# A change to a kernel

A Trainium2 kernel in Tile. Each change is traced through the code before it is run; then its result is given, and at the end why.

## The inputs

From the reference program:

~~~python
D_MODEL = 1024
BATCH = 1
SEQ = 1024
DEPTH = 1
HEAD_DIM = 64
HEADS_PER_GROUP = 4
DILATED_GROUPS = ((128, 1), (512, 4), (2048, 16))
N_GROUPS = len(DILATED_GROUPS)
N_ATTN_HEADS = N_GROUPS * HEADS_PER_GROUP
ATTN_WIDTH = N_ATTN_HEADS * HEAD_DIM
ATTN_OUT_WIDTH = HEADS_PER_GROUP * HEAD_DIM
ROT_DIM = HEAD_DIM // 4
ROPE_THETA = 500000.0
BLOCK = 128
POOL_WINDOWS = (2, 4, 8, 16)
POOL_GROUP_WIDTH = 128
POOL_WIDTH = len(POOL_WINDOWS) * POOL_GROUP_WIDTH
N_BRANCHES = 2
IN_WIDTH = 3 * ATTN_WIDTH + POOL_WIDTH + N_BRANCHES * D_MODEL
D_FF = 2816
RMS_EPS = 1e-6
kernel_name = "hybrid_dilated_attn_pool_macaron_block"
_drawn_inputs = setup_inputs
def setup_inputs(seed: int = 0) -> dict:
    key = jax.random.key(seed)
    ks = jax.random.split(key, 20)
    f32 = jnp.float32
    def nrm(k, shape, fan_in):
        return jax.random.normal(k, shape, f32) * (fan_in ** -0.5)
    def gain(k, shape):
        return 1.0 + 0.02 * jax.random.normal(k, shape, f32)
    L = DEPTH
    return {
        "x": jax.random.normal(ks[0], (BATCH, SEQ, D_MODEL), f32),
        "ffn1_norm": gain(ks[1], (L, D_MODEL)),
        "ffn1_w1": nrm(ks[2], (L, D_MODEL, D_FF), D_MODEL),
        "ffn1_w3": nrm(ks[3], (L, D_MODEL, D_FF), D_MODEL),
        "ffn1_w2": nrm(ks[4], (L, D_FF, D_MODEL), D_FF),
        "mix_norm": gain(ks[5], (L, D_MODEL)),
        "w_in": nrm(ks[6], (L, D_MODEL, IN_WIDTH), D_MODEL),
        "w_branch_attn": nrm(ks[7], (L, ATTN_OUT_WIDTH, D_MODEL), ATTN_OUT_WIDTH),
        "w_branch_pool": nrm(ks[8], (L, POOL_WIDTH, D_MODEL), POOL_WIDTH),
        "pool_w": nrm(ks[9], (L, len(POOL_WINDOWS), POOL_GROUP_WIDTH, POOL_GROUP_WIDTH), POOL_GROUP_WIDTH),
        "pool_scale": gain(ks[10], (L, POOL_WIDTH)),
        "w_out": nrm(ks[11], (L, D_MODEL, D_MODEL), D_MODEL),
        "ffn2_norm": gain(ks[12], (L, D_MODEL)),
        "ffn2_w1": nrm(ks[13], (L, D_MODEL, D_FF), D_MODEL),
        "ffn2_w3": nrm(ks[14], (L, D_MODEL, D_FF), D_MODEL),
        "ffn2_w2": nrm(ks[15], (L, D_FF, D_MODEL), D_FF),
        "final_norm": gain(ks[16], (D_MODEL,)),
    }
def setup_inputs(seed=0):
    import zlib
    import numpy as np
    out = dict(_drawn_inputs(seed))
    spreads = {}
    factors = {'ffn1_norm': 6.117,
     'mix_norm': 5.766,
     'pool_scale': 17.093,
     'ffn2_norm': 24.269,
     'final_norm': 8.19}
    for name, (base, spread) in spreads.items():
        noise = np.random.default_rng([zlib.crc32(name.encode()), seed]).standard_normal(out[name].shape)
        drawn = base * np.exp(spread * noise) if base else spread * noise
        out[name] = __import__('jax').numpy.asarray(drawn.astype(out[name].dtype))
    for name, factor in factors.items():
        out[name] = (out[name] * factor).astype(out[name].dtype)
    return out
~~~

## The kernel

This version passes the check below. Parts that the changes do not touch are left out, as marked.

~~~python
import math
from contextlib import ExitStack
import numpy as np
import concourse.bass as bass
import concourse.tile as tile
from concourse import mybir
from concourse._compat import with_exitstack
F32 = mybir.dt.float32
F32R = mybir.dt.float32r
AF = mybir.ActivationFunctionType
OP = mybir.AluOpType
AX = mybir.AxisListType
P = 128
S = 1024
D = 1024
NT = S // P
KT = D // P
DFF = 2816
NFT = DFF // P
EPS = 1e-6
HALF = 512
# ... lines 22 to 36 left out
class Stream:
    def __init__(self, nc, pool):
        self.nc, self.pool = nc, pool
        self.pieces, self.tiles = [], {}
        self.depth = self.n_loaded = self.n_used = self.n_back = self.end = 0
    def load(self):
        while self.n_loaded < min(self.end, self.n_back + self.depth):
# ... lines 44 to 58 left out
    def get(self):
        j = self.n_used
        self.n_used += 1
        return self.tiles.pop(j)
# ... lines 63 to 65 left out
NPAIR = NFT // 2
PAIRS = [slice(j, min(j + 2, NPAIR)) for j in range(0, NPAIR, 2)]
class Product:
    def __init__(self, left, right, loads, drops, to):
        self.left, self.right, self.loads, self.drops, self.to = left, right, loads, drops, to
# ... lines 71 to 79 left out
MIX = []
# ... lines 81 to 85 left out
AHEAD = 4
# ... lines 87 to 119 left out
):
    nc = tc.nc
    ve, ac, gp, pe = nc.vector, nc.scalar, nc.gpsimd, nc.tensor
# ... lines 123 to 125 left out
    keep = ctx.enter_context(sbuf("keep", "right"))
# ... lines 127 to 131 left out
    def tmp(name):
        return keep.tile([P, 1024], F32, tag="tmp", bufs=TMP_BUFS, name=name)
    def row(name):
        return keep.tile([P, 1024], F32, tag="raw", bufs=RAW_BUFS, name=name)
    def h_tile(name):
        return keep.tile([P, D], F32, tag="h", bufs=NT, name=name)
# ... lines 138 to 150 left out
    raws = Stream(nc, keep)
    def ffn_pieces(w1, w3, w2, ahead):
        order = [(j, w, i) for j in range(NPAIR) for w in (w1, w3) for i in range(2)]
        order.sort(key=lambda o: (o[2], o[0]) if o[0] < ahead else (2,))
        spare = lambda j, i: (h_tile,) if ahead == 3 and (j, i) == (0, 1) else ()
        raws.pieces += [(w[2 * j + i], (1024,), *spare(j, i)) for j, w, i in order]
        by = w2.rearrange("(j o p) c -> o p j c", o=2, p=P)
        for m in DOWN:
            for js in PAIRS:
                for k, n in m.loads:
                    raws.pieces.append((by[k][:, js, n * HALF:(n + 1) * HALF], (js.stop - js.start, HALF)))
# ... lines 162 to 178 left out
    for m, pr in enumerate(DOWN):
        for s in range(2):
            if m > 0 and len(pr.right) > 1:
                late_o[m, s] = len(LATE)
                LATE.append(([w_o_block(kn, s) for kn in pr.right[:2]], pr.right[2], 1024))
    late_w = [dram.tile([P, 2, late[2]], F32, name=f"late_w{i}") for i, late in enumerate(LATE)]
    ffn_pieces(w1a, w3a, w2a, 3)
    blocks_of = [mix_blocks(*m) for m in MIX]
    raws.pieces += [b[0] for b in blocks_of[:AHEAD]]
    for q, b in enumerate(blocks_of):
        raws.pieces += b[1:] if q < AHEAD else b
        if 0 < q <= len(LATE):
            raws.pieces += LATE[q - 1][0]
    raws.end = len(raws.pieces)
    ffn_pieces(w1b, w3b, w2b, 2)
    inv = {}
    def squares(t, out):
        inv[t] = small.tile([P, 2], F32, tag="nst", name=f"nst_{t}")
        ac.activation(out, h[t], AF.Square, accum_out=inv[t][:, 0:1])
    def inverse(t):
        st = inv[t]
        ve.tensor_scalar(st[:, 0:1], st[:, 0:1], 1.0 / D, EPS, op0=OP.mult, op1=OP.add)
        gp.tensor_tensor(st[:, 1:2], st[:, 0:1], mhalf, op=OP.pow)
    def scaled(t, out, gain):
        ve.scalar_tensor_tensor(out, h[t], inv.pop(t)[:, 1:2], gain, op0=OP.mult, op1=OP.mult)
    def scaled_part(t, c, gain):
        ve.scalar_tensor_tensor(h[t][:, c], h[t][:, c], inv[t][:, 1:2], gain[:, c], op0=OP.mult, op1=OP.mult)
    def norm_rows(t, gain, name, alloc=row):
        y = alloc(f"hn_{name}{t}")
        squares(t, y)
        inverse(t)
# ... lines 210 to 212 left out
    LOWS, HIGHS = slice(0, HALF), slice(HALF, S)
    def sums_of_x(pool, name, order, **kw):
        return {
            s: tuple(pool.tile([P, 4, HALF], F32R, name=f"x{part}_{s}_{name}", **kw) for part in ("hi", "lo"))
            for s in order
        }
    class Sevens:
        def __init__(self, name, X, fw, fs=None):
            self.name, self.X, self.fw, self.fs = name, X, fw, fs or fw
            self.n_lo = 0
        def half_tile(self, tag, n):
            return self.fs.tile([P, HALF], F32, tag=tag, bufs=4, name=f"{tag}_{self.name}{n}")
# ... lines 225 to 231 left out
        def product(self, p, w, x, start=True):
            hi, lo = self.X[x]
            for k in range(4):
                r = slice(k * P, (k + 1) * P)
                for q, (a, b) in enumerate(three((w[:, 0, r], w[:, 1, r]), (hi[:, k, :], lo[:, k, :]))):
                    pe.matmul(p, a, b, start=(start and k == 0 and q == 0), stop=(k == 3 and q == 2),
                              skip_group_check=not start)
    ORDER = (1, 6, 2, 7, 5, 4, 3)
    class Quad:
        def __init__(self, sv, n):
            self.sv, self.n = sv, n
            self.a = []
            self.bank, self.w = {}, {}
        def get(self):
            r = raws.get()
            self.a += [r[:, :HALF], r[:, HALF:]]
        def operand(self, m, eng=None):
            if not self.a or (m not in (1, 2) and len(self.a) == 2):
                self.get()
            a11, a12 = self.a[:2]
            a21, a22 = self.a[2:] or (None, None)
            n, half_tile = self.n, self.sv.half_tile
            if m == 1:
                src = a11
            elif m == 2:
                src = a12
            elif m == 4:
                src = a22
            elif m == 6:
                self.s1 = half_tile("s", f"{n}1")
                ve.tensor_tensor(self.s1, a21, a22, op=OP.add)
                self.s2 = half_tile("s", f"{n}2")
                ve.tensor_tensor(self.s2, self.s1, a11, op=OP.subtract)
                src = self.s2
            elif m == 7:
                src = half_tile("s", f"{n}3")
                ve.tensor_tensor(src, a11, a21, op=OP.subtract)
            elif m == 5:
                src = self.s1
            else:
                src = half_tile("s", f"{n}4")
                ve.tensor_tensor(src, a12, self.s2, op=OP.subtract)
            self.w[m] = self.sv.split(src, f"{n}{m}", eng)
        def run(self, m, back=True):
            if m not in self.w:
                self.operand(m)
            w, n = self.w.pop(m), self.n
            x = {1: "b11", 2: "b21", 3: "b22", 4: "t4", 5: "t1", 6: "t2", 7: "t3"}[m]
            key = {1: "x", 2: "x", 5: "v", 3: "v"}.get(m, m)
            if m not in (2, 3):
                self.bank[key] = bank("mm" if key in ("x", "v") else "acc", f"u_{self.sv.name}{n}{m}")
            self.sv.product(self.bank[key], w, x, start=m not in (2, 3))
            if m == 3 and back:
                raws.back(2)
            return self.bank[key]
    class Rows:
        def __init__(self, X, what, src, t, tag="acc"):
            q = t % 4
            self.hi, self.lo = (v[:, :, q * P:(q + 1) * P] for v in X[what])
            p = bank(tag, f"x_{what}_{t}")
            self.p = p.rearrange("p (k q) -> p k q", k=4)
            for k in range(4):
                pe.transpose(self.p[:, k, :], src[:, k * P:(k + 1) * P], ident)
            ac.activation(self.hi, self.p, AF.Copy)
        def lower(self):
            ve.tensor_tensor(self.lo, self.p, self.hi.bitcast(F32), op=OP.subtract)
    class Entry:
        def __init__(self, sv, todo, low, more):
            self.sv, self.todo, self.low, self.more = sv, todo, low, more
            self.banks = {}
        def operand(self, i):
            if i < len(self.todo):
                self.todo[i][0].operand(self.todo[i][1], gp)
        def out(self, i):
            self.todo[i][2](self.todo[i][1], self.banks.pop(i))
        def product(self, i):
            self.banks[i] = self.todo[i][0].run(self.todo[i][1])
        def run(self, high, after, first=0):
            X = self.sv.X
            y = high(4, 1)
            for t in range(4, NT):
                i = first + 2 * (t - 4)
                k = i + 1
                self.product(i)
                if t + 1 < NT:
                    high(t + 1, 0)
                lo = self.low[t - 4]
                b11, b21, b12, b22 = lo[:, LOWS], lo[:, HIGHS], y[:, LOWS], y[:, HIGHS]
                s = Rows(X, "b22", b22, t)
                t1, t3 = b11, b21
                t2, t4 = (self.sv.half_tile("s", f"{n}_{t}") for n in ("t2", "t4"))
                ve.tensor_tensor(t1, b12, b11, op=OP.subtract)
                ve.tensor_tensor(t2, b22, t1, op=OP.subtract)
                ve.tensor_tensor(t4, t2, b21, op=OP.subtract)
                gp.tensor_tensor(t3, b22, b12, op=OP.subtract)
                s.lower()
                self.operand(i + 2)
                self.out(i)
                self.product(k)
                self.operand(k + 2)
                rs = [Rows(X, what, src, t) for what, src in (("t1", t1), ("t2", t2), ("t4", t4), ("t3", t3))]
                if t + 1 < NT:
                    y = high(t + 1, 1)
                for r in rs:
                    r.lower()
                self.out(k)
                after(t)
# ... lines 339 to 354 stand in the diff
        def b(self, m):
            self.b_out(m, self.B.run(m))
        def a_out(self, m, p):
            lows, highs = slice(0, HALF), slice(HALF, S)
            u2 = self.place(0, highs)
            if m == 1:
                ac.activation(u2, p, AF.Copy)
            elif m == 6:
                ve.tensor_tensor(u2, p, u2, op=OP.add)
            elif m == 2:
                ac.activation(self.place(0, lows), p, AF.Silu)
            elif m == 7:
                ve.tensor_tensor(self.place(1, lows), p, u2, op=OP.add)
# ... lines 368 to 378 left out
        def b_out(self, m, p):
# ... lines 380 to 389 left out
            elif m == 7:
                u[3] = self.sv.half_tile("u", f"{j}3")
                ve.tensor_tensor(u[3], p, u[2], op=OP.add)
            elif m == 5:
                c = self.sv.half_tile("u", f"{j}4")
# ... lines 395 to 405 left out
        def finish(self, place=None):
            for _ in self.parts(place):
                pass
        def parts(self, place=None):
            j, y = self.j, self.y
            lows, highs = slice(0, HALF), slice(HALF, S)
            a11, a21, a12, a22 = (y[0][:, lows], y[0][:, highs], y[1][:, lows], y[1][:, highs])
            def spill(m, src):
                nc.sync.dma_start(self.sums[m][j // 2][:, j % 2, :], src)
            both = (place or row)(f"gb_{self.sv.name}{j}")
            spill(2, a11)
            spill(3, a22)
            ve.tensor_tensor(both, y[0], y[1], op=OP.add)
            spill(4, both[:, lows])
            spill(1, both[:, highs])
            yield
            ve.tensor_tensor(a21, a21, a11, op=OP.subtract)
            ve.tensor_tensor(a12, a12, a22, op=OP.subtract)
            spill(6, a12)
            spill(5, a21)
            e = both[:, lows] if place else self.sv.half_tile("u", f"{j}5")
# ... lines 427 to 447 stand in the diff
        with tc.manual_schedule():
            items = [(w, m, out) for w, out in ((end.A, end.a_out), (end.B, end.b_out)) for m in ORDER]
            n = len(items)
            res = []
            for k, (w, m, out) in enumerate(items):
                if k + 2 < n:
                    items[k + 2][0].operand(items[k + 2][1])
                if k == 7:
                    d.load(0, tmp)
                    d.load(1, row)
                if k == n - 4:
                    d.sums_w(0)
                if k == n - 2:
                    raws.back(2)
                    d.sums_w(1)
                res.append(w.run(m, k < n - 1))
                if k == n - 1:
                    d.dp = room()
                    d.load(2)
                    d.begin(0)
                if k > 0:
                    items[k - 1][2](items[k - 1][1], res[k - 1])
            d.begin(1)
            end.b_out(ORDER[-1], res[-1])
        return d
    def spilled(name):
        return [
            [dram.tile([P, js.stop - js.start, HALF], F32, name=f"gs_{name}{m}_{js.start}") for js in PAIRS]
            for m in range(7)
        ]
    class Down:
        def __init__(self, name, sums, half_tile, pair):
            self.name, self.sums, self.half_tile = name, sums, half_tile
            self.parts = pair.parts(self.place)
            self.steps = [(m, s) for m in range(len(DOWN)) for s in range(len(PAIRS))]
            self.held, self.g, self.ops, self.banks = {}, {}, {}, {}
            self.n_lo = 0
            self.right = {}
# ... lines 486 to 490 left out
        def load(self, i, alloc=None):
            alloc = alloc or (tmp if i > 3 else lambda n: self.dp.tile([P, 1024], F32, tag="g", bufs=2, name=n))
            m, s = self.steps[i]
            g = alloc(f"g_{self.name}{i}").rearrange("p (a c) -> p a c", a=2)[:, :self.size(i)]
            nc.sync.dma_start(g, self.sums[DOWN[m].left][s])
            self.g[i] = g
        def split(self, side, srcs, n):
            hi, lo = (
                self.dp.tile([P, 2, HALF], F32R, tag=f"{side}{part}", bufs=3, name=f"{side}{part}_{self.name}{n}")
# ... lines 500 to 505 left out
            for src in srcs:
# ... lines 507 to 509 left out
                for q in range(n if eng is gp else 1):
                    o = slice(q, q + 1) if eng is gp else slice(0, n)
# ... lines 512 to 515 left out
        def sums_w(self, i):
            m, s = self.steps[i]
            pr = DOWN[m]
            for kn in pr.loads:
                self.held[kn, s] = raws.get()
# ... lines 521 to 525 left out
            for a in range(self.size(i)):
                t = self.half_tile("s", f"w{i}_{a}").rearrange("p (a c) -> p a c", a=1)
                ve.tensor_tensor(t, self.held[x, s][:, a:a + 1], self.held[y, s][:, a:a + 1], op=op)
                self.right[i].append(t)
        def begin(self, i):
# ... lines 531 to 533 left out
            w = self.split("b", self.right.pop(i), i)
            for kn in DOWN[m].drops:
                del self.held[kn, s]
            raws.back(len(DOWN[m].drops))
            self.ops[i] = (self.split("a", [self.g.pop(i)], i), w)
        def multiply(self, i, t):
            m, s = self.steps[i]
            if m not in self.banks:
                self.banks[m] = [bank(("mm", "acc")[m % 2], f"d_{self.name}{m}_{q}") for q in range(4)]
            (a, w), size = self.ops[i], self.size(i)
            ts = slice(t * P, (t + 1) * P)
            for j in range(size):
                first, last = s == 0 and j == 0, s == len(PAIRS) - 1 and j == size - 1
                for q, (l, r) in enumerate(three(tuple(v[:, j, ts] for v in a), tuple(v[:, j, :] for v in w))):
                    pe.matmul(self.banks[m][t], l, r, start=(first and q == 0), stop=(last and q == 2))
# ... lines 549 to 552 left out
        def run(self, pool, after, tick=None):
            def half_tile(tag, n):
                return pool.tile([P, HALF], F32, tag=tag, bufs=4, name=f"{tag}_{self.name}{n}")
            self.half_tile = half_tile
            n = len(self.steps)
            done = []
            for i, (m, s) in enumerate(self.steps):
                if i < n - 2:
                    for t in range(4):
                        self.multiply(i, t)
                if i == n - 1:
                    for t in range(4):
                        self.multiply(i - 1, t)
                        self.multiply(i, t)
                        self.add(m, t)
                        after(m, t)
                if done:
                    self.add(*done[0])
                    after(*done.pop(0))
                if s == len(PAIRS) - 1:
                    done = [(m, t) for t in range(4)]
                self.ops.pop(i - 1, None)
                if m == len(DOWN) - 1 and tick is None:
                    raws.depth = max(3, len(PAIRS) + 1 - s)
                if i == 1:
                    next(self.parts, None)
                if i + 3 < n:
                    self.load(i + 3)
                if i + 2 < n:
                    self.begin(i + 2)
                if i == 0:
                    next(self.parts)
                if tick is not None:
                    tick(i)
# ... lines 587 to 593 left out
    X = sums_of_x(scope.enter_context(sbuf("x1")), "f1", SUMS)
    for t in range(NT):
        h.append(h_tile(f"x{t}"))
# ... lines 597 to 599 left out
    gain_row = keep.tile([P, D], F32, tag="gain", bufs=1, name="gain_ffn1")
    square = row("square")
    columns_tile = tmp("columns")
    columns = columns_tile.rearrange("p (k c) -> p k c", k=KT)
    def load_all():
        nc.scalar.dma_start(ident, c_ident)
        load_rows(0, 1, 2, 3)
        raws.depth = 2
        raws.load()
        load_rows(4)
        raws.depth = 3
        raws.load()
        load_rows(5)
        raws.depth = 4
        raws.load()
        load_rows(6, 7)
        raws.depth = 6
        raws.load()
    def pre_run(sv, todo, first, low):
        return Entry(sv, [(*((q.A, m, q.a_out), (q.B, m, q.b_out))[k],) for q, m in todo for k in range(2)], low,
                     lambda n: first.A.operand((6, 7)[n]))
    def begin_up1():
        load_all()
        idle = bank("mm", "idle")
        def keep_on(n):
            for _ in range(n):
                pe.matmul(idle[:, :P], ones, ones, start=True, stop=True)
        def widen(b):
            k = slice(4 * b, 4 * b + 4)
            ve.tensor_copy(columns[:, k], gain1[:, k, None].to_broadcast([P, 4, P]))
        def gains(b):
            p = bank("acc", f"gain{b}")
            for k in range(4):
                pe.transpose(p[:, k * P:(k + 1) * P], columns[:, 4 * b + k], ident)
            return p
        r = {}
# ... lines 636 to 642 stand in the diff
        inverse(0)
        g = [gains(b) for b in range(2)]
# ... lines 645 to 672 stand in the diff
        squares(4, square2)
        for t in (0, 1):
            rows(t, "b21", HIGHS)
        entry.product(1)
        entry.out(0)
        entry.operand(2)
        entry.operand(3)
        inverse(4)
        r[0].lower()
        for t in (2, 3):
            rows(t, "b21", HIGHS)
            r[t - 1].lower()
        entry.product(2)
        entry.out(1)
        squares(5, square2)
        r[3].lower()
        entry.product(3)
        entry.operand(4)
        entry.out(2)
        entry.operand(5)
        entry.out(3)
        def high(t, part):
            if part == 0:
                inverse(t)
                return
            scaled(t, h[t], gain_row)
            return h[t]
        def after(t):
            if t + 2 < NT:
                squares(t + 2, square2)
            if t == 5:
# ... lines 704 to 710 stand in the diff
    def down_room(name):
        return dstack.enter_context(sbuf(f"down_{name}"))
    def room1():
        scope.close()
        X_mix.update(sums_of_x(mstack.enter_context(sbuf("xa")), "mix", ("b21", "b11")))
        return down_room("f1")
    def load_residual():
        for t in range(NT):
            h[t] = h_tile(f"h{t}")
            nc.scalar.dma_start(h[t], x[t * P:(t + 1) * P, :])
        gains_of.append(load_gain(mix_norm, "mix"))
    def load_small():
# ... lines 723 to 725 left out
    with sbuf("up1", "right") as fp:
        sv1 = Sevens("f1", X, fp)
        with tc.manual_schedule():
            begun = begin_up1()
        down = up(sv1, sums, load_residual, "f1", room1, begun)
    raws.depth = RAW_BUFS
    qk_dram = [dram.tile([2, 2, HD, S], F32, name=f"qk{u}") for u in range(HPAIRS * GROUPS)]
    rot_dram = [[dram.tile([2, 2, 2, 16, HALF], F32, name=f"rot{u}_{n}") for n in range(2)]
# ... lines 734 to 750 left out
    class Mix:
        def __init__(self, sv, q):
            self.kind, self.g, self.hp = MIX[q]
            self.q = q
            self.quad = Quad(sv, f"m{q}")
            self.order = self.g if self.kind in ("qk", "v") else 0
            self.y, self.then = [], None
        def place(self, row_, half):
            while len(self.y) <= row_:
                n = f"y_m{self.q}_{len(self.y)}"
                early = self.q < 2 and not self.y
                self.y.append(fm.tile([P, S], F32, tag="y", bufs=2, name=n) if early else h_tile(n))
            return by_tiles(self.order, self.y[row_], half)
        def out(self, m, p):
            p = from_bank(self.order, p)
            gate = self.kind == "gate"
            if m == 1:
                ac.activation(self.place(0, 1), p, AF.Copy)
            elif m == 6:
                u2 = self.place(0, 1)
                ve.tensor_tensor(u2, p, u2, op=OP.add)
            elif m == 2:
                ac.activation(self.place(0, 0), p, AF.Sigmoid if gate else AF.Copy)
            elif m == 7:
                ve.tensor_tensor(self.place(1, 0), p, self.place(0, 1), op=OP.add)
            else:
                if m == 5:
                    c = self.place(1, 1)
                    ve.tensor_tensor(c, p, self.place(1, 0), op=OP.add)
                elif m == 4:
                    c = self.place(1, 0)
                    ve.scalar_tensor_tensor(c, p, -1.0, c, op0=OP.mult, op1=OP.add)
                else:
                    c = self.place(0, 1)
                    ve.tensor_tensor(c, p, c, op=OP.add)
                if gate:
                    self.then = c
        def activate(self):
            if self.then is not None:
                ac.activation(self.then, self.then, AF.Sigmoid)
                self.then = None
        def finish(self):
            return {"qk": self.rotate, "v": self.turn, "pool": self.window, "gate": self.store}[self.kind]()
# ... lines 794 to 798 left out
        def rotate(self):
# ... lines 800 to 809 left out
            ro = tmp(f"ro{u}").rearrange("p (a c) -> p a c", a=2)
# ... lines 811 to 822 left out
        def turn(self):
            yield 1
            for hp in range(HPAIRS):
                u = hp * GROUPS + self.g
                parts = [keep.tile([P, S], F32R, tag="h", bufs=NT, name=f"v{u}_{part}") for part in range(2)]
                for b in range(2):
                    p = bank("acc", f"tv{u}_{b}")
# ... lines 830 to 832 left out
                    hi, lo = (v[:, b * HALF:(b + 1) * HALF] for v in parts)
# ... lines 834 to 837 left out
                for part, v in enumerate(parts):
                    nc.sync.dma_start(v_dram[u][:, part], v.bitcast(F32))
        def window(self):
            yield 1
            for a in range(2):
                g, y = self.g + a, self.y[a]
                w = POOL_WINDOWS[g]
                two = [tmp(f"pw{g}_{j}") for j in range(1 if g == 0 else 2)]
# ... lines 846 to 861 left out
                for c in (LOWS, HIGHS):
# ... lines 863 to 867 left out
                for c in (LOWS, HIGHS):
                    p = bank("acc", f"pm{g}_{len(ps)}")
                    for q, (l, r) in enumerate(three(w_parts, (hi[:, c], lo[:, c]))):
                        pe.matmul(p, l, r, start=(q == 0), stop=(q == 2))
                    ps.append(p)
# ... lines 873 to 877 left out
                for part, v in enumerate((hi, lo)):
                    nc.sync.dma_start(pool_dram[g][:, part], v.bitcast(F32))
    pool_w_in = []
    def load_pool_w():
        pool_w_in.append(fm.tile([P, 2, HALF], F32R, tag="y", bufs=2, name="pool_w"))
# ... lines 883 to 887 left out
    def split_late(i):
        pieces, op, n = LATE[i]
        flat = [raws.get() for _ in pieces]
# ... lines 891 to 893 left out
        if op is None:
            hi = keep.tile([P, 1024], F32R, tag="tmp", bufs=TMP_BUFS, name=f"late_hi{i}")[:, :n]
        else:
            hi = flat[1].bitcast(F32R)
            for c in (LOWS, HIGHS):
# ... lines 899 to 907 left out
        for part, v in enumerate((hi, lo)):
            nc.sync.dma_start(late_w[i][:, part], v.bitcast(F32))
        raws.back(len(pieces))
    ring = {}
    def load_ring(u, tile):
        ring[u] = []
        for a in range(2):
            y, hi = tile(F32, f"qk{u}_{a}_in"), tile(F32R, f"qk{u}_{a}_hi")
# ... lines 916 to 920 left out
            ring[u].append((hi, y.bitcast(F32R), y))
    def split_ring(u, n):
        hi, lo, y = ring[u][n // 2]
        c = (LOWS, HIGHS)[n % 2]
# ... lines 925 to 933 left out
        return keep.tile([P, S], F32R, tag="h", bufs=NT, name=name)
    def row_part(name):
        return keep.tile([P, S], F32R, tag="raw", bufs=RAW_BUFS, name=name)
    v_of = {}
    def load_values(u, tile=part_tile):
        v_of[u] = [tile(f"v{u}_{part}_in") for part in range(2)]
        for part, v in enumerate(v_of[u]):
# ... lines 941 to 951 left out
    items = [(q, m) for q in range(len(MIX)) for m in ORDER if q >= AHEAD or m not in (1, 2)]
    def mix_operand(k):
        if k < len(items):
            q, m = items[k]
            if q == len(mixes):
                mixes.append(Mix(svm, q))
            mixes[q].quad.operand(m, None if k > 1 else gp)
    entry = Entry(svm, [(q.quad, m, q.out) for j in (0, 2) for m in (1, 2) for q in mixes[j:j + 2]], h[:4],
                  mix_operand)
    with sbuf("steps1", "right") as pool:
# ... lines 962 to 965 left out
        def load_rope():
            given.append(own_row("rope")[:, :768].rearrange("p (i c) -> p i c", i=GROUPS * NT))
# ... lines 968 to 974 left out
        def make_table(g, tag):
            tab = own_row(f"table{g}").rearrange("p (s c) -> p s c", s=2)
            for s in range(2):
                p = bank(tag, f"table{g}_{s}")
# ... lines 979 to 983 left out
        def rows_first(t, tag):
            rs = [Rows(X_mix, "b11", h[t][:, LOWS], t, tag), Rows(X_mix, "b21", h[t][:, HIGHS], t, tag)]
            for r in rs:
                r.lower()
        def after1(m, t):
            if m == len(DOWN) - 3:
                nc.sync.dma_start(h_dram[0][t], h[t])
                squares(t, own_row(f"square{t}"))
            elif m == len(DOWN) - 1:
                nc.sync.dma_start(h_dram[0][4 + t], h[4 + t])
                if t < 3:
                    rows_y[4 + t] = tmp(f"hn_mix{4 + t}")
                    squares(4 + t, rows_y[4 + t])
                if 0 < t < 3:
                    inverse(3 + t)
        def scale_in_place(t):
            scaled(t, h[t], gains_of[0])
        tasks = {
# ... lines 1002 to 1008 left out
            31: [(inverse, 0)],
            32: [(inverse, 1), (scale_in_place, 0)],
            33: [(inverse, 2), (scale_in_place, 1), (rows_first, 0, "mm")],
            34: [(inverse, 3), (scale_in_place, 2), (rows_first, 1, "mm")],
            35: [(scale_in_place, 3), (rows_first, 2, "mm")],
            37: [(rows_first, 3, "acc")],
            39: [(entry.operand, 0), (entry.operand, 1)],
# ... lines 1016 to 1019 left out
        raws.load()
        with tc.manual_schedule():
            down.run(pool, after1, tick)
    dstack.close()
    X_mix.update(sums_of_x(mstack.enter_context(sbuf("xb")), "mix", ("b22", "t2", "t3", "t1", "t4")))
    def high_mix(t, part):
        if part == 0:
            if t > 5:
                inverse(t)
# ... lines 1029 to 1031 left out
    def after_mix(t):
        if t == 4:
            rows_y[7] = tmp("hn_mix7")
            squares(7, rows_y[7])
    with tc.manual_schedule():
        entry.run(high_mix, after_mix)
        later, results = [], {}
        load_table(0)
        for k in range(len(items) + 4):
            if k - 1 in results and items[k - 1][1] == 1:
                mixes[items[k - 1][0]].out(1, results.pop(k - 1))
            mix_operand(k + 2)
            if k - 2 in range(len(items)):
                mixes[items[k - 2][0]].activate()
            if k < len(items):
                q, m = items[k]
                results[k] = mixes[q].quad.run(m)
                if m == 7 and 0 < q <= len(LATE):
                    later.append([k + 1, split_late(q - 1)])
            if k - 1 in results:
                q, m = items[k - 1]
                mixes[q].out(m, results.pop(k - 1))
                if m == 3:
                    later.append([k, mixes[q].finish()])
            for job in list(later):
                if job[0] <= k:
                    wait = next(job[1], 0)
# ... lines 1059 to 1067 left out
            if k == len(items) - 12:
                later.append([k, first_ring()])
            if k == len(items) - 4:
# ... lines 1071 to 1083 left out
    def open_w_o():
        wo_pools.append(wo.enter_context(sbuf(f"wo{len(wo_pools)}", "right")))
# ... lines 1086 to 1095 left out
    def first_w_o():
        x, y, how = DOWN[0].right
        for st in range(2):
            a, b = (load_block(kn, st, tmp, f"w_o_in{st}_{n}") for n, kn in enumerate((x, y)))
            for _ in range(3):
# ... lines 1101 to 1112 left out
    def split_whole(i, eng):
        w, src = w_o_tile(i), w_o_in.pop(i)
        ac.activation(w[:, 0], src, AF.Copy)
        for q in range(2 if eng is gp else 1):
            c = slice(q, q + 1) if eng is gp else slice(0, 2)
# ... lines 1118 to 1120 left out
    slots = [(hp, g, i) for hp in range(HPAIRS) for g in ((0, 1, 2), (1, 2, 0))[hp] for i in range(NT)]
# ... lines 1122 to 1127 left out
    st_dram = [[dram.tile([S, 4], F32, name=f"st{hp}_{g}") for g in range(GROUPS)] for hp in range(HPAIRS)]
# ... lines 1129 to 1133 left out
        by = d.rearrange("(b p r) c -> b p r c", b=2, r=4)
# ... lines 1135 to 1170 left out
    def factor_rows(hp, g, half):
        p = bank("mm", f"fa{hp}_{g}_{half}")
# ... lines 1173 to 1177 left out
    def blocks(g, i):
        return 1 if tokens(g, i)[2] is None else 2
    T = {}
    def scores(s):
# ... lines 1182 to 1185 left out
        ps = [bank("mm", f"s{s}_{a}")[:, :n * P] for a in range(2)]
        (qhi, qlo, _), (khi, klo, _) = ring[u]
        for j, (l, r) in enumerate(three((qhi, qlo), (khi, klo))):
# ... lines 1189 to 1192 left out
    def masked(s):
# ... lines 1194 to 1197 left out
        p = d.pop("s")
        if g == 0:
            st = stats[hp][:, 0, i, :]
        else:
            if i == 0:
                own_stats[hp, g] = att_small.tile([P, NT, 4], F32, name=f"own_stats{hp}_{g}")
# ... lines 1204 to 1210 left out
    def exponents(s):
        hp, g, i = slots[s]
        d = T[s]
        st, e = d.pop("st"), d["e"]
# ... lines 1215 to 1223 left out
    def trans_p(q):
        tiles, n = pair(q)
        banks = [bank("acc", f"tp{q}_{j}") for j in range(-(-n // HALF))]
        tp[q] = []
        for s, c0, w in tiles:
            p = banks[c0 // HALF][:, c0 % HALF:c0 % HALF + w] if n <= HALF else banks[s % 2][:, :w]
            e = T[s].pop("e").rearrange("p a c -> p (a c)")
            for j in range(w // P):
                pe.transpose(p[:, j * P:(j + 1) * P], e[:, j * P:(j + 1) * P], ident)
            tp[q].append((p, c0, w))
        if n <= HALF:
            tp[q] = [(banks[0][:, :n], 0, n)]
    def split_p(q):
        tiles, n = pair(q)
        hi = a2.tile([P, 2 * HALF], F32R, tag="ehi", name=f"ehi{q}")
        lo = a2.tile([P, 2 * HALF], F32R, tag="elo", name=f"elo{q}")
        todo = tp.pop(q)
# ... lines 1241 to 1248 left out
    def values(q):
        both = bank("acc", f"o{q}")
        for s in (2 * q, 2 * q + 1):
# ... lines 1252 to 1255 left out
            pt = d.pop("pt")
# ... lines 1257 to 1266 left out
    def gather(s):
        hp, g, i = slots[s]
        p = T.pop(s)["o"]
        t0, step, _ = tokens(g, i)
        cols = slice(t0, t0 + step * (P - 1) + 1, step)
        if i == 0:
            own[hp, g] = sums_o.tile([P, S], F32, tag="o", bufs=HPAIRS * GROUPS, name=f"o{hp}_{g}")
# ... lines 1274 to 1277 left out
    def combine(hp, half, adds, lower):
        c = (LOWS, HIGHS)[half]
# ... lines 1280 to 1285 left out
        if half == 0:
            att_parts[hp] = [part_tile(f"att{hp}_{part}") for part in range(2)]
# ... lines 1288 to 1295 left out
    def branch(n):
# ... lines 1297 to 1305 left out
        for j, (a, b) in enumerate(todo):
            pe.matmul(p, a, b, start=(j == 0), stop=(j == 11))
            if j == 11:
                ends.append((n, p))
# ... lines 1310 to 1312 left out
    def end_branches():
        while ends:
            n, p = ends.pop(0)
# ... lines 1316 to 1319 left out
            if half == 1:
                stores.append((by_pool[d], gb))
# ... lines 1322 to 1324 left out
    def send():
        while stores:
            nc.sync.dma_start(*stores.pop())
# ... lines 1328 to 1333 left out
    def load_ya(j):
        late["ya"].append((tmp if j < 3 else row)(f"ya{j}").bitcast(F32R).rearrange("p (q d c) -> p q d c", q=2, d=2))
# ... lines 1336 to 1348 left out
    def merge(k):
# ... lines 1350 to 1358 left out
        for j, (a, b) in enumerate(todo):
            pe.matmul(p, a, b, start=(j == 0), stop=(j == 5))
        t = merge_in.pop(k)
        ve.tensor_tensor(t[:, 0], t[:, 0], p, op=OP.mult)
        if (half, d % 2) not in merged:
            merged[half, d % 2] = late["merged"].tile([P, 4, HALF], F32, name=f"merged{half}_{d % 2}")
# ... lines 1365 to 1367 left out
    def advance(gen, n=1):
        for _ in range(n):
            next(gen, None)
# ... lines 1371 to 1387 left out
    with tc.manual_schedule():
# ... lines 1389 to 1392 left out
        factors = [make_factors(hp, eng) for hp, eng in enumerate((gp, ve))]
        combines = [[combine(hp, half, adds, lower) for half in range(2)]
                    for hp, (adds, lower) in enumerate((((gp, gp), gp), ((gp, ve), ve)))]
        splits = {}
        for q in range(N // 2):
# ... lines 1398 to 1400 left out
            if q > 0:
                trans_p(q - 1)
                splits[q - 1] = split_p(q - 1)
                next(fill, None)
                if q % 4 != 3:
                    next(fill, None)
# ... lines 1407 to 1436 left out
        next(fill, None)
# ... lines 1438 to 1442 left out
        next(fill, None)
# ... lines 1444 to 1447 left out
        for n in range(8):
            advance(combines[1][n // 4])
            if n != 3:
                next(fill, None)
# ... lines 1452 to 1457 left out
    assert next(fill, None) is None
    left_b.close()
    x2, m1 = ExitStack(), ExitStack()
    late["wc"] = ctx.enter_context(sbuf("wc2"))
    late["xa"] = x2.enter_context(sbuf("x2a"))
    late["merged"] = m1.enter_context(sbuf("merged"))
    gain2 = load_gain(ffn2_norm, "ffn2")
    op = wo.enter_context(sbuf("ops", "right"))
    X2 = {}
    fs = ExitStack()
    sv2 = Sevens("f2", X2, late["wc"])
    def reload(t):
        h[t] = h_tile(f"h{t}_again")
        nc.sync.dma_start(h[t], h_dram[0][t])
    sums = spilled("f2")
# ... lines 1473 to 1479 stand in the diff
        0: ((0, 0), (1, 1), OP.add), 1: ((1, 0), (1, 1), OP.add), 2: ((0, 0),), 3: ((1, 1),),
        4: ((0, 0), (0, 1), OP.add), 5: ((1, 0), (0, 0), OP.subtract), 6: ((0, 1), (1, 1), OP.subtract),
    }
    STEPS = 2 * len(DOWN)
    ops, banks = {}, {}
    def scratch(n):
        return op.tile([P, D], F32, tag="sum", bufs=2, name=n)
    lefts = {}
    def sum_o(i):
        m, st = divmod(i, 2)
        left = LEFT[DOWN[m].left]
        srcs = [merged[b][:, 2 * st:2 * st + 2] for b in left[:2]]
# ... lines 1492 to 1499 left out
    def lo_o(i):
        hi, lo = ops[i]
        ve.tensor_tensor(lo, lefts.pop(i), hi.bitcast(F32), op=OP.subtract)
# ... lines 1503 to 1505 left out
    def multiply_o(i, t):
        m, st = divmod(i, 2)
        if m not in banks:
            banks[m] = [bank(("acc", "mm")[m % 2], f"wo{m}_{q}") for q in range(4)]
        w, ts = w_o_parts[i], slice(t * P, (t + 1) * P)
        for j in range(2):
            for q, (l, r) in enumerate(three(tuple(v[:, j, ts] for v in ops[i]), tuple(w[:, v, j] for v in range(2)))):
# ... lines 1513 to 1528 left out
    def rows_first2(t):
        return [Rows(X2, "b11", h[t][:, LOWS], t), Rows(X2, "b21", h[t][:, HIGHS], t)]
# ... lines 1531 to 1535 left out
    with tc.manual_schedule():
# ... lines 1537 to 1563 left out
        X2.update(sums_of_x(late["xa"], "f2", ("b21", "b11")))
# ... lines 1565 to 1577 left out
        for t in range(4):
            add_o(m - 2, t)
            nc.sync.dma_start(h_dram[1][t], h[t])
            squares(t, tmp(f"square_{t}"))
        inverse(0)
        lo_o(STEPS - 2)
        inverse(1)
        scaled2(0)
        hi_o(STEPS - 1)
        inverse(2)
        scaled2(1)
        inverse(3)
# ... lines 1590 to 1593 left out
        raws.end = len(raws.pieces)
        raws.depth = 4
        raws.load()
# ... lines 1597 to 1600 left out
        r.append(rows_first2(2))
        step_o(STEPS - 3, range(2, 4))
        lower(r[2])
        r.append(rows_first2(3))
# ... lines 1605 to 1607 left out
        entry2.operand(0)
        entry2.operand(1)
        for t in range(4):
# ... lines 1611 to 1614 left out
            if t < 3:
                rows_y[4 + t] = tmp(f"hn_f2_{4 + t}")
                squares(4 + t, rows_y[4 + t])
            if t > 0:
                inverse(3 + t)
# ... lines 1620 to 1623 left out
        sv2.fs = fs.enter_context(sbuf("fs2", "right"))
        X2.update(sums_of_x(x2.enter_context(sbuf("x2b")), "f2", ("t2", "t3", "t1", "t4", "b22")))
        raws.depth = 5
        raws.load()
        def high2(t, part):
            if part == 0:
                if t > 6:
                    inverse(t)
                return
            if t > 4:
                scaled2(t)
            return rows_y[t]
        def after_o(t):
            if t == 4:
                rows_y[7] = row("hn_f2_7")
                squares(7, rows_y[7])
        entry2.run(high2, after_o)
    raws.depth = 6
    raws.load()
    def load_residual2():
        for t in range(NT):
# ... lines 1645 to 1651 stand in the diff
    def own_row(n):
        return pool.tile([P, D], F32, tag="row", bufs=2, name=n)
    def after2(m, t):
        if m != len(DOWN) - 3 and m != len(DOWN) - 1:
            return
        if m == len(DOWN) - 1:
            t += 4
        rows = slice(t * P, (t + 1) * P)
        if t < NT - 1:
            nc.sync.dma_start(out[rows, :], norm_rows(t, final_gain, "n4", own_row if t < 4 else row))
            return
        y = row("hn_last")
# ... lines 1664 to 1675 left out
    with sbuf("steps2", "right") as pool:
        raws.load()
        with tc.manual_schedule():
            down.run(pool, after2)
    dstack.close()
def _constants():
# ... lines 1682 to 1694 left out
    for g in range(GROUPS):
        for i in range(NT):
            t0, step, _ = tokens(g, i)
            rope[:, g * NT + i] = table[t0 + step * np.arange(P)]
    cnt = np.zeros((1, 4, 16), f)
    for g, w in enumerate(POOL_WINDOWS):
# ... lines 1701 to 1705 left out
def _layout(i):
    a = {k: np.asarray(v) for k, v in i.items()}
# ... lines 1708 to 1719 left out
    for hp in range(HPAIRS):
        for g in range(GROUPS):
# ... lines 1722 to 1724 left out
            qkv.append(rows.transpose(1, 0, 2))
# ... lines 1726 to 1740 left out
def kernel(**inputs):
# ... lines 1742 to 1746 left out
    for name in _ORDER:
        v = np.ascontiguousarray(given[name])
        arrays[f"in_{name}_dram"] = v
        args.append(nc.dram_tensor(f"in_{name}_dram", v.shape, mybir.dt.from_np(v.dtype), kind="ExternalInput").ap())
    args.append(nc.dram_tensor("out_0_dram", (S, D), F32, kind="ExternalOutput").ap())
# ... lines 1752 to 1755 left out
~~~

## The check

Each version is built for the chip and then run in the instruction-level simulator with its race detector on. The run must end, and the outputs must be finite and agree with the reference within bounds. A version can fail by a data race, a semaphore race, a deadlock, NaN or inf, wrong values, a read of memory that it has not written, or a refusal by the build. The simulator fills memory that was never written with NaN and refuses most reads of bytes that still belong to an earlier tile. Tile gives a tile its slot at its first write; tiles of one tag take their slots in the order in which the code first writes them, while other ready work may be reordered; a deadlock over slots is found when the kernel is built. The race detector takes semaphore waits and drains, with what follows from them, as order. Queue order serves between TensorE's matmuls and transposes, except in the row-tile case below; on another engine it does not order a compute instruction's write after an earlier compute instruction's read, whatever the distance. It also counts as data races, when nothing orders them, two engines on one PSUM bank and 32-partition quadrant, reads included; two matmuls from different row tiles of one tiling mode into one bank and quadrant; and two Pool instructions in which different Q7 cores both read or both write the same 16 partitions, the cores being counted from each operand's start partition. A wait on an engine's compute instruction covers its earlier compute instructions. Most reads of SBUF or PSUM bytes last written under another tensor's name are refused, padding included.

## Change 1, to the kernel above

~~~diff
--- before.py
+++ after.py
@@ -339,16 +339,16 @@
                 if t >= NT - 2:
                     self.more(t - NT + 2)
     class Pair:
-        def __init__(self, sv, j, sums, spare=False):
+        def __init__(self, sv, j, sums, early=False, spare=False):
             self.sv, self.j, self.sums = sv, j, sums
-            self.place_of = h_tile if spare else tmp
+            self.place_of = [h_tile if spare else tmp, h_tile if early else tmp]
             self.u2 = (lambda n: h_tile(f"u2_{n}")[:, :HALF]) if spare else (lambda n: sv.half_tile("u", n))
             self.y = []
             self.A, self.B = Quad(sv, f"{j}a"), Quad(sv, f"{j}b")
             self.u = {}
         def place(self, row, cols):
             while len(self.y) <= row:
-                self.y.append(self.place_of(f"y_{self.sv.name}{self.j}_{len(self.y)}"))
+                self.y.append(self.place_of[len(self.y)](f"y_{self.sv.name}{self.j}_{len(self.y)}"))
             return self.y[row][:, cols]
         def a(self, m):
             self.a_out(m, self.A.run(m))
@@ -427,21 +427,44 @@
             ve.tensor_tensor(e, a11, a22, op=OP.add)
             spill(0, e)
     def up(sv, sums, between, name, room, begun):
-        for j in range(NPAIR - 1):
-            ms = [m for m in ORDER if j not in begun or m not in (1, 2)]
-            q = begun.pop(j, None) or Pair(sv, j, sums)
-            for m in ms:
+        with tc.manual_schedule():
+            last = ORDER[-1]
+            items = [(q, w, m, out) for q in begun for w, out in ((q.A, q.a_out), (q.B, q.b_out))
+                     for m in ORDER if m not in (1, 2)]
+            then = Pair(sv, len(begun), sums)
+            ahead = [(w, m) for _, w, m, _ in items] + [(then.A, m) for m in ORDER[:2]]
+            parts, res = [], []
+            for k, (q, w, m, out) in enumerate(items):
+                ahead[k + 2][0].operand(ahead[k + 2][1])
+                res.append(w.run(m))
+                if m == last:
+                    raws.depth = 6 if q is not begun[-1] else 4
+                if k > 0:
+                    p, _, m, out = items[k - 1]
+                    out(m, res[k - 1])
+                    for g in parts:
+                        next(g, None)
+                    if p is not q:
+                        parts.append(p.parts())
+            out = items[-1][3]
+            out(last, res[-1])
+            for g in parts:
+                for _ in g:
+                    pass
+            begun[-1].finish()
+        for j in range(len(begun), NPAIR - 1):
+            q, then = then or Pair(sv, j, sums), None
+            for m in ORDER:
                 q.a(m)
-            raws.depth = 6 if begun else 4
             if j == NPAIR - 2:
                 between()
-            for m in ms[:-2]:
+            for m in ORDER[:-2]:
                 q.b(m)
             if j == NPAIR - 2:
                 end = Pair(sv, NPAIR - 1, sums)
                 for m in ORDER[:2]:
                     end.A.operand(m)
-            for m in ms[-2:]:
+            for m in ORDER[-2:]:
                 q.b(m)
             q.finish()
         d = Down(name, sums, sv.half_tile, end)
@@ -636,7 +659,7 @@
         def rows(t, what, c):
             scaled_part(t, c, gain_row)
             r[t] = Rows(X, what, h[t][:, c], t)
-        keep_on(16)
+        keep_on(12)
         widen(0)
         squares(0, square)
         widen(1)
@@ -645,28 +668,28 @@
         keep_on(2)
         ve.tensor_copy(gain_row[:, LOWS], g[0])
         squares(1, square)
+        squares(2, square)
         rows(0, "b11", LOWS)
         inverse(1)
-        squares(2, square)
         keep_on(2)
+        inverse(2)
+        squares(3, square)
         rows(1, "b11", LOWS)
         r[0].lower()
-        inverse(2)
-        squares(3, square)
-        keep_on(4)
+        keep_on(3)
         rows(2, "b11", LOWS)
+        inverse(3)
         r[1].lower()
-        inverse(3)
-        ve.tensor_copy(gain_row[:, HIGHS], g[1])
-        pairs = [Pair(sv1, j, sums, j == 2) for j in range(3)]
+        keep_on(3)
+        pairs = [Pair(sv1, j, sums, True, j == 2) for j in range(3)]
         entry = pre_run(sv1, [(q, m) for m in (1, 2) for q in pairs[:2]] + [(pairs[2], m) for m in (1, 2)],
                         pairs[0], h[:4])
         entry.operand(0)
-        keep_on(4)
         rows(3, "b11", LOWS)
         r[2].lower()
-        keep_on(3)
+        keep_on(2)
         r[3].lower()
+        ve.tensor_copy(gain_row[:, HIGHS], g[1])
         entry.product(0)
         entry.operand(1)
         square2 = columns_tile
@@ -704,7 +727,7 @@
                 raws.depth = 8
                 raws.load()
         entry.run(high, after, 4)
-        return dict(enumerate(pairs))
+        return pairs
     sums = spilled("f1")
     mstack, dstack = ExitStack(), ExitStack()
     X_mix = {}
@@ -1473,7 +1496,7 @@
     def room2():
         x2.close()
         return down_room("f2")
-    pairs = [Pair(sv2, j, sums) for j in range(2)]
+    pairs = [Pair(sv2, j, sums, True) for j in range(2)]
     entry2 = pre_run(sv2, [(q, m) for q in pairs for m in (1, 2)], pairs[0], h)
     rows_y = {}
     LEFT = {
@@ -1645,7 +1668,7 @@
             h[t] = h_tile(f"h{t}_last")
             nc.scalar.dma_start(h[t], h_dram[1][t])
         gains_of.append(load_gain(final_norm, "final"))
-    down = up(sv2, sums, load_residual2, "f2", room2, dict(enumerate(pairs)))
+    down = up(sv2, sums, load_residual2, "f2", room2, pairs)
     fs.close()
     raws.depth = RAW_BUFS
     final_gain = gains_of[1]
~~~

### Trace

1. The hunks in order.
 - `Pair` gains `early`. `place_of` becomes a two-entry list: row 0 in `tmp` or `h`, row 1 in `h` when early.
 - `place` indexes that list by `len(self.y)`.
 - `up` takes a list `begun`. It runs those pairs under `manual_schedule` with operands two items ahead, outputs one item behind and `parts()` spread over later items, then pre-splits two operands of the next pair `then`. Touched: tags `s`, `u`, `raw`, `h`, `tmp`, the split tiles, PSUM tags `mm`/`acc`, and `raws.depth`.
 - `begin_up1`: fewer `keep_on` matmuls, reordered `squares`/`inverse`, and the `gain_row[:, HIGHS]` copy moved later.
 - The return value is a list, the f2 pairs become early, and the second `up` call passes the list.

2. `place`: row 0 is created first (m=1) and row 1 at m=7, so `len(self.y)` is 0, then 1. The printed code never goes to row 2. `Pair(sv1, j, sums, True, j == 2)` matches the new parameter order; `Pair(sv, NPAIR - 1, sums)` gets `tmp` twice. The left-out lines of `a_out` and `b_out` are not judged.

3. Does `h` (8 slots) overflow in f1? x0..x7 fill all eight. `Entry.run` uses h[t-4] and h[t] at trip t, so trips 4 and 5 free four slots. Four newcomers want slots during the entry: raw pieces 6 and 7 (the `spare` lambda), pair 2's row 0 and its `u2`. After the entry all x tiles are dead. The new row-1 tiles of pairs 0, 1 and 2 then make 4 + 3 = 7 live at most. The eight residual tiles come from `between()` at j = 9, after every begun pair has been finished by the drain and `begun[-1].finish()`. It fits.

4. f2: seven of the eight `h{t}_again` tiles, all but that of t = 4, are live into `entry2.run`. Row 1 of pair 0 is first written when item 1 (A, m=7) is output at k=1+1, after the entry, in which the printed reads of h[0..3] and of h[5..7] (through `scaled2`) end. Two tiles are then wanted and eight slots are coming free. `load_residual2` again follows at j = 9. In `tmp`, each early pair now takes one tile instead of two, so demand falls.

5. Operand look-ahead: are items 0 and 1 prepared? `more(0)` and `more(1)` at t = 6 and 7 call `first.A.operand(6)` and `(7)`, and items 0 and 1 are exactly A of pair 0 with m=6 and m=7. At k=0, `ahead[2]` is m=5. `ahead` has n+2 entries, so the last trip k=n-1 reads index n+1, which is `then.A` with m=6. Afterwards `q.a(1)` and `q.a(6)` find their entries in `self.w`, and m=2 splits its own. `end` is prepared in the same way.

6. Can `raws.get()` pop an unloaded piece? f1 puts six i=0 pieces first, then six i=1 pieces.
 - k=3 (B0, m=6) takes piece 7; with the printed `raws.depth = 8` load, 0..7 are loaded.
 - k=4 backs 2, so the limit is 10, and the depth then drops to 6. k=8 takes piece 8, k=13 piece 9.
 - k=14 makes n_back 6, limit 12; k=18 and k=23 take 10 and 11.
 - k=24 backs to 10 at depth 6, limit 16; k=28 and 29 take 12 and 13.

 f2: depth 6 loads 0..5 after the entry. k=3 takes 5; k=4 raises the limit to 8; k=8 and 13 take 6 and 7; k=14 raises it to 12; k=18 and 19 take 8 and 9. Every get is covered.

7. Raw slots: the old loop set depth 6 after A of every begun pair except the last, where its pop left `begun` empty and gave 4. The new line `6 if q is not begun[-1] else 4` gives the same values after A's m=3. `gb` of pair 0 is now written at k=11, after B0's back at k=9, and its last spill is issued at k=12. The next `raws.back` is at k=14. So `gb` still sits between the same two loads as before; live f1 raw tiles there are pieces 2-5, 8, 9 and `gb`, seven, the same as under the old order. No raw load comes earlier in the code than the spills that free `gb`.

8. `u` (4 slots): pairs 0 and 1 hold `u2` from the entry; f1's pair 2 uses `h`. Pair 0's B adds `u3` and `u4`, making four in the printed lines. Its `e` comes at k=12, after B0's last output, while pair 1 runs A, whose printed outputs use no `u`. `s` (4 slots): s1 ends with the split for m=5, s2 with m=3's subtraction, s3 and s4 with their own splits. The next quad's m=6 operand is called after the previous quad's m=3 operand, so s1..s4 are finished in code order first. Split tiles live at once: k, k+1, k+2, the same three as in the printed tail loop that uses the same `Sevens`. No cycle appears.

9. PSUM and output order: `run(k)` precedes `out(k-1)`. The m=5 value in key `v` is output at the m=4 trip; m=3 then accumulates into that bank at the next trip, so the read is issued before the write and Tile orders them as accesses of one tile. m=6, 7 and 4 take `acc`, with about two live. Items' outputs run in list order, so A's rows are complete before B consumes them; `parts.append(p.parts())` comes after pair p's last output. The rebinding of `m` and `out` inside the trip follows the `m == last` test, and `q` is untouched. At the end, `items[-1][3]` outputs the last bank before the last `finish()`.

10. `begin_up1`: `squares(t)` precedes `inverse(t)` and that precedes `rows(t, ...)` for t = 0..3. Tiles nst 0..3 were already all live until the b21 rows, so `nst` sees no higher peak. The first reader of `gain_row[:, HIGHS]` is `rows(0, "b21", HIGHS)`, after `squares(4, square2)`; the copy now stands before `entry.product(0)`, so it is still written first.

11. Does holding g[1] in `acc` longer block? Live banks: g1, r0, r1 (three); r0 lowered, r2 in (three); r1 lowered, r3 in (three). Then r2 and r3 are lowered and g1 is copied out. `banks[m]` holds four `acc` tiles at once elsewhere, so three fit. The Trainium skill requires bank-and-quadrant separation between engines only where nothing orders their accesses; these are distinct tiles in distinct banks, with `idle` in `mm`.

12. Operands: the new row-1 tiles are F32 [P, 1024] SBUF tiles from partition 0, like the `tmp` ones, and GpSimd gains no PSUM operand. The two-input VectorE instructions keep equal start quadrants, the condition that the skill's vector page sets. Fewer idle matmuls change only timing.

13. Weighing: no fault was found on the printed lines. The riskiest access is the row-1 tile in `h` inside the manual region; the end of `Entry.run` with at most seven live tiles closes it, and `between()` at j = 9 keeps it clear of the residual. The remaining doubt is slot counts in left-out lines, which would show as a deadlock. Forecast: the version should pass.

Verdict before the run: it passes the check (chance of passing: 85 in 100).

### Result

The version passed the check. It also gave the right result on a Trainium2 chip.

## Why change 1 passed

A near version deadlocked:

~~~text
DeadlockException: Deadlock detected!
Tile y_f11_1_991 (needed by I-992, InstTensorTensor from kernel.py::367) is waiting for a slot of tag 'tmp' of pool 'keep' (bufs=3); all of that tag's slots are held by y_f10_0_346, y_f10_1_788, y_f11_0_407.
If the tiles on a line above must be live at the same time, raise bufs= for their tag or give some of them another tag.
  line 1775, in kernel: with tile.TileContext(nc) as tc:
~~~

From that version to this one:

~~~diff
--- before.py
+++ after.py
@@ -340,7 +340,7 @@
                     self.more(t - NT + 2)
     class Pair:
-        def __init__(self, sv, j, sums, spare=False):
+        def __init__(self, sv, j, sums, early=False, spare=False):
             self.sv, self.j, self.sums = sv, j, sums
-            self.place_of = h_tile if spare else tmp
+            self.place_of = [h_tile if spare else tmp, h_tile if early else tmp]
             self.u2 = (lambda n: h_tile(f"u2_{n}")[:, :HALF]) if spare else (lambda n: sv.half_tile("u", n))
             self.y = []
@@ -349,5 +349,5 @@
         def place(self, row, cols):
             while len(self.y) <= row:
-                self.y.append(self.place_of(f"y_{self.sv.name}{self.j}_{len(self.y)}"))
+                self.y.append(self.place_of[len(self.y)](f"y_{self.sv.name}{self.j}_{len(self.y)}"))
             return self.y[row][:, cols]
         def a(self, m):
@@ -682,5 +682,5 @@
         r[1].lower()
         keep_on(3)
-        pairs = [Pair(sv1, j, sums, j == 2) for j in range(3)]
+        pairs = [Pair(sv1, j, sums, True, j == 2) for j in range(3)]
         entry = pre_run(sv1, [(q, m) for m in (1, 2) for q in pairs[:2]] + [(pairs[2], m) for m in (1, 2)],
                         pairs[0], h[:4])
@@ -1497,5 +1497,5 @@
         x2.close()
         return down_room("f2")
-    pairs = [Pair(sv2, j, sums) for j in range(2)]
+    pairs = [Pair(sv2, j, sums, True) for j in range(2)]
     entry2 = pre_run(sv2, [(q, m) for q in pairs for m in (1, 2)], pairs[0], h)
     rows_y = {}
~~~

The tightest place is tag `tmp`, which the message gives as `bufs=3`. The entry already writes row 0 of pairs 0 and 1. Pair 0's m=7 then adds its row 1, so three tiles are held.

In the reordered loop `parts.append(p.parts())` comes at k=10. The first `next(g, None)` at k=11 stops at `yield`. The second, at k=12, holds `spill(6, a12)`, `spill(5, a21)` and `ve.tensor_tensor(e, a11, a22, op=OP.add)`, the last reads of pair 0's rows. But `out(m, res[k - 1])` precedes `next(g, None)` in the trip, and at k=12 it is pair 1's m=7, which first writes `y_f11_1`. That write waits for a slot whose last readers stand later in the code. The message names this set: `y_f10_0`, `y_f10_1`, `y_f11_0` hold the slots.

The passing version has `h_tile if early else tmp` for row 1. Only two row tiles of f1's begun pairs then sit in `tmp`, since pair 2's row 0 is already in `h`. In the old loop `q.finish()` ended pair 0 before pair 1's row 1. The f2 hunk removes the same pattern; its deadlock was not run.

The deciding rule, a slot at first write and a build-time slot deadlock, comes from the stated check and the message; it bites here because `up` runs these items under `manual_schedule`, which keeps the written order on each engine.

The trace in hindsight. The forecast was right. Step 4 came nearest with "each early pair now takes one tile instead of two, so demand falls". It never counted `tmp` against its slots or set pair 1's m=7 output against pair 0's remaining parts at k=12. Step 13 put the main risk in `h`, so the tight tag was passed over.

Step 7 is false in "its last spill is issued at k=12": `spill(4, both[:, lows])` and `spill(1, both[:, highs])` both stand before `yield`, so `gb`'s last spill is issued at k=11. The conclusion survives, since the next `raws.back` is at k=14.

Step 8 rested partly on left-out output lines. The pass settles the doubt in step 13 about slot counts there.

To carry over. When a loop delays one item's finishing reads into the next item's trips, count the tiles of each tag live at the next item's first write, and check whether that write stands before the last reads that free a slot.
